# A change to a kernel

A Trainium2 kernel in raw Bass. Each change is traced through the code before it is run; then its result is given, and at the end why.

## The inputs

From the reference program:

~~~python
D_MODEL = 1024
BATCH = 1
SEQ = 1024
DEPTH = 1
CHUNK = 64
Q_BLOCK = 128
EPS = 1e-6
DA_HEADS = 4
DA_HEAD_DIM = 64
DA_V_DIM = 2 * DA_HEAD_DIM
DA_WIDTH = DA_HEADS * DA_V_DIM
ALIBI_MAX = 8.0
RET_HEADS = 4
RET_QK_DIM = 64
RET_V_DIM = 128
RET_WIDTH = RET_HEADS * RET_V_DIM
MIX_WIDTH = DA_WIDTH + RET_WIDTH
DA_Q_COLS = DA_HEADS * 2 * DA_HEAD_DIM
DA_K_COLS = DA_HEADS * 2 * DA_HEAD_DIM
DA_V_COLS = DA_WIDTH
RET_Q_COLS = RET_HEADS * RET_QK_DIM
RET_K_COLS = RET_HEADS * RET_QK_DIM
RET_V_COLS = RET_WIDTH
RET_G_COLS = RET_WIDTH
IN_COLS = DA_Q_COLS + DA_K_COLS + DA_V_COLS + RET_Q_COLS + RET_K_COLS + RET_V_COLS + RET_G_COLS
MOE_GROUPS = 4
MOE_EXPERTS_PER_GROUP = 8
MOE_EXPERTS = MOE_GROUPS * MOE_EXPERTS_PER_GROUP
MOE_TOP_K = 2
MOE_HIDDEN = 512
MOE_BLOCK = 128
N_MIXERS = 4
D_FF = 4 * D_MODEL
RMS_EPS = 1e-6
CONV_KERNEL = 31
SHORT_CONV = 3
FOX_HEADS = 16
FOX_HEAD_DIM = D_MODEL // FOX_HEADS
GLA_HEADS = 4
GLA_DK = D_MODEL // 2
GLA_DV = D_MODEL
def setup_inputs(seed=0):
    out = dict(first_inputs(seed))
    for name, value in second_inputs(seed + 1).items():
        if name != "x":
            out[name + "_2"] = value
    return out
def setup_inputs(seed=0):
    import zlib
    import numpy as np
    out = dict(_drawn_inputs(seed))
    spreads = {}
    factors = {'da_lambda_q2': 8.0,
     'router_group_b': 4.538,
     'router_expert_b': 3.091,
     'a_b_in_2': 4.532,
     'a_ln_b_2': 5.151,
     'a_b_out_2': 3.086}
    for name, (base, spread) in spreads.items():
        noise = np.random.default_rng([zlib.crc32(name.encode()), seed]).standard_normal(out[name].shape)
        drawn = base * np.exp(spread * noise) if base else spread * noise
        out[name] = __import__('jax').numpy.asarray(drawn.astype(out[name].dtype))
    for name, factor in factors.items():
        out[name] = (out[name] * factor).astype(out[name].dtype)
    return out
~~~

## The kernel

This version passes the check below. Parts that the changes do not touch are left out, as marked.

~~~python
import math
from contextlib import ExitStack
import numpy as np
import concourse.bass as bass
from concourse import mybir
F32 = mybir.dt.float32
F16 = mybir.dt.float16
BF16 = mybir.dt.bfloat16
I32 = mybir.dt.int32
ALU = mybir.AluOpType
ACT = mybir.ActivationFunctionType
AX = mybir.AxisListType
P = 128
S = 1024
D = 1024
TT = S // P
KT = D // P
NH = 4
DH = 64
DV = 128
CHUNK = 64
EPS = 1e-6
NE = 32
NG = 4
EG = NE // NG
HID = 512
DFF = 4 * D
TAPS = 31
LAMBDA_INIT = 0.8 - 0.6 * math.exp(-0.3 * 0)
WS = 64.0
IWS = 1.0 / WS
UC = 512
UK = 4
SLOTS = 4
BLK_MAX = NE + 15
NOVER = BLK_MAX - NE
PAD = TAPS - 1
DENSE_A = 16
def constants():
# ... lines 40 to 52 left out
    ar = lambda n: np.tile(np.arange(n, dtype=np.float64), (P, 1))
# ... lines 54 to 66 left out
RET_COLS = NH * P + NH * DH + NH * P + 2 * DV
M_ID, M_IO, M_IOB = 0, P, 2 * P
M_REV = M_IOB + BLK_MAX + 1
M_TOK = M_REV + NE
M_EPS = M_TOK + TT
M_ONE = M_EPS + 1
MISC_COLS = M_ONE + P
class Chain:
    def __init__(self, engine, sem, base=0):
        self.engine, self.sem, self.n, self.base = engine, sem, 0, base
    def done(self, instruction):
        self.n += 1
        instruction.then_inc(self.sem, 1)
        self.engine.wait_ge(self.sem, self.base + self.n)
def build(nc, a, out):
    with ExitStack() as ctx:
        def sb(name, cols, dt=F32, rows=P):
            return ctx.enter_context(nc.sbuf_tensor(name, [rows, cols], dt))
        def sem(name):
            return ctx.enter_context(nc.semaphore(name))
        H = sb("resid", TT * D)[:, :].rearrange("p (t d) -> p t d", t=TT)
        XTF = sb("xt", 2 * KT * S // 2)
        XH = XTF[:, 0:4096].bitcast(F16).rearrange("p (k t) -> p k t", k=KT)
        XL = XTF[:, 4096:8192].bitcast(F16).rearrange("p (k t) -> p k t", k=KT)
        stage = sb("stage", SLOTS * UK * UC)
        split = sb("split", SLOTS * 2 * UK * UC, F16)
        AR = sb("arena", 12288)
# ... lines 94 to 98 left out
        Z = sb("zone", 2304)
# ... lines 100 to 135 left out
        WORK = AR[:, 8192:12288]
# ... lines 137 to 142 left out
        XG = [XTF[:, 1024 * i:1024 * i + 1024] for i in range(2)]
# ... lines 144 to 147 left out
        YG = [[AR[:, 2048 * i + 1024 * k:2048 * i + 1024 * k + 1024] for k in range(2)] for i in range(4)]
        XO, XOT = XTF[:, 4096:5120], XTF[:, 5120:6144]
# ... lines 150 to 154 left out
        U = AR[:, 0:KT * (PAD + S)].rearrange("p (k t) -> p k t", k=KT)
# ... lines 156 to 165 left out
        xn_rows = nc.dram_tensor("xn_rows", (S, D), F32, kind="Internal").ap()
        y_rows = nc.dram_tensor("y_rows", ((BLK_MAX + 1) * P, D), F32, kind="Internal").ap()
        x2_rows = nc.dram_tensor("x2_rows", (TT, P, D), F32, kind="Internal").ap()
        PS = ctx.enter_context(nc.psum_tensor("ps", [P, 4, 512], F32))
        PT = ctx.enter_context(nc.psum_tensor("pt", [P, 4, 512], F32))
        def tpair(par):
            return PT[:, 2 * par:2 * par + 2, :].rearrange("p b (k c) -> p (b k) c", k=4)
        def wstage(s):
            return stage[:, s * 2048:(s + 1) * 2048] if s < SLOTS else AR[:, (s - 4) * 2048:(s - 3) * 2048]
        def whi(s):
            if s < SLOTS:
                return split[:, s * 4096:s * 4096 + 2048]
            return AR[:, 4096 + (s - 4) * 2048:4096 + (s - 4) * 2048 + 1024].bitcast(F16)
        def wlo(s):
            if s < SLOTS:
                return split[:, s * 4096 + 2048:(s + 1) * 4096]
            return AR[:, 4096 + (s - 4) * 2048 + 1024:4096 + (s - 3) * 2048].bitcast(F16)
        QR = AR[:, 0:2048].rearrange("p (t s) -> p t s", t=2)
        KR = AR[:, 2048:4096].rearrange("p (t s) -> p t s", t=2)
        VR = AR[:, 4096:8192].rearrange("p (t v) -> p t v", t=TT)
        SG = AR[:, 8192:12288].rearrange("p (t v) -> p t v", t=TT)
        Qh, Ql, Kh, Kl = [AR[:, 2048 * i:2048 * i + 2048].bitcast(F16).rearrange("p (h s) -> p h s", h=NH)
                          for i in range(4)]
        V = AR[:, 8192:12288].rearrange("p (t v) -> p t v", t=TT)
# ... lines 190 to 206 left out
        s_rsc = sem("ret_scores")
        s_rm = sem("ret_masked")
        s_rst = sem("ret_state")
        s_ro = sem("ret_out")
        s_rss = sem("ret_std")
# ... lines 212 to 293 left out
        def load_unit(eng, n):
            s, r = n % SLOTS, n // SLOTS
            if r:
                eng.wait_ge(s_wh[s], r)
                eng.wait_ge(s_wo[s], r)
            eng.dma_start(wstage(s), a["w_dense_a"][n]).then_inc(s_wl[s], 16)
        def split_hi(act, n):
            s, r = n % SLOTS, n // SLOTS
            act.wait_ge(s_wl[s], 16 * (r + 1))
            if r:
                g = last_group(n - SLOTS)
                act.wait_ge(s_full[g % 4], g // 4 + 1)
            nc.scalar.activation(whi(s), wstage(s), ACT.Copy, scale=WS).then_inc(s_wh[s], 1)
        def split_lo(dve, n):
            s, r = n % SLOTS, n // SLOTS
            dve.wait_ge(s_wh[s], r + 1)
            nc.vector.scalar_tensor_tensor(out=wlo(s), in0=wstage(s), scalar=WS, in1=whi(s),
                                           op0=ALU.mult, op1=ALU.subtract).then_inc(s_wo[s], 1)
        def product(pe, out_ap, lh, ll, rh, rl, start, stop):
            nc.tensor.matmul(out_ap, lh, rh, start=start, stop=False)
            nc.tensor.matmul(out_ap, lh, rl, start=False, stop=False)
            return nc.tensor.matmul(out_ap, ll, rh, start=False, stop=stop)
        def last_group(n):
            return 8 * (n // 2) + 7 if n < 12 else 62 + (n - 12) // 2
# ... lines 318 to 337 left out
        def norm_stats(act, ch, t):
            ch.done(nc.scalar.activation(junk[:, :], H[:, t, :], ACT.Square, accum_out=ss[:, t:t + 1]))
            nc.scalar.activation(std[:, t:t + 1], ss[:, t:t + 1], ACT.Sqrt, bias=eps, scale=1.0 / D)\
                .then_inc(s_std, 1)
        def xn_wait(dve, r, t):
            n = TT * r + t
            if n >= 2:
                dve.wait_ge(s_tr, n - 1)
        def norm_scale(dve, ch, r, t, nstd):
            dve.wait_ge(s_std, nstd)
            ch.done(nc.vector.reciprocal(rstd[:, t:t + 1], std[:, t:t + 1]))
            xn_wait(dve, r, t)
            nc.vector.scalar_tensor_tensor(out=xn[:, t % 2, :], in0=H[:, t, :], scalar=rstd[:, t:t + 1],
                                           in1=gb[:, :], op0=ALU.mult, op1=ALU.mult).then_inc(s_xn, 1)
        def transposes(pe, r, t, src):
            n = TT * r + t
            pe.wait_ge(s_xn, n + 1)
            if n >= 2:
                pe.wait_ge(s_xl, n - 1)
            for k in range(KT):
                i = nc.tensor.transpose(tpair(t % 2)[:, k, :], src(t, k), ident)
            i.then_inc(s_tr, 1)
        def xt_hi(act, r, t):
            act.wait_ge(s_tr, TT * r + t + 1)
            nc.scalar.activation(XH[:, :, t * P:(t + 1) * P], tpair(t % 2), ACT.Copy).then_inc(s_xh, 1)
        def xt_lo(dve, r, t):
            dve.wait_ge(s_xh, TT * r + t + 1)
            nc.vector.tensor_tensor(XL[:, :, t * P:(t + 1) * P], tpair(t % 2), XH[:, :, t * P:(t + 1) * P],
                                    ALU.subtract).then_inc(s_xl, 1)
        FM = [True, False, False, True, True, False]
        def chunk_groups(c):
            if c == 0:
                return [(4 * th + ft, ft, th) for th in range(2) for ft in range(4)]
            if FM[c]:
                return [(8 * c + 2 * ft + th, ft, th) for ft in range(4) for th in range(2)]
            return [(8 * c + t, 0, t) for t in range(TT)]
        def chunk_dest(c, ft, tk):
            tok = slice(tk * 512, tk * 512 + 512)
            return [lambda: (QR if ft < 2 else KR)[:, ft % 2, tok], lambda: VR[:, tk, :], lambda: SG[:, tk, :],
                    lambda: (Qh[:, ft, tok], Ql[:, ft, tok]), lambda: (Kh[:, ft, tok], Kl[:, ft, tok]), lambda: V[:, tk, :]][c]()
        CHUNK_SCALE = [IWS, IWS, IWS, IWS * DH ** -0.5, IWS, IWS]
        BLOCKS = [(h, i) for h in range(NH) for i in range(TT)]
        NB = len(BLOCKS)
        def aT(par):
            return XTF[:, 4096 + par * 1024:4096 + (par + 1) * 1024].rearrange("p (k q) -> p k q", k=KT)
        def PB(par, m):
            return XTF[:, (2 * par + m) * 1024:(2 * par + m + 1) * 1024]
        def SC(m):
            return PS[:, 2 * m:2 * m + 2, :].rearrange("p b c -> p (b c)")
        sT = [xn[:, 0, 0:512], xn[:, 0, 512:1024]]
        qd = [xn[:, 1, 0:512], xn[:, 1, 512:1024]]
        ktok = [junk[:, 256:512], junk[:, 512:768]]
        state = junk[:, 0:256]
        lam_in = AR[:, 10240:10496]
        lam_dot = AR[:, 10496:10624].rearrange("p (j d) -> p j d", j=2)
        BASE = [4, 4, 4, 4, 0, 0]
        def expert_load(sp, kind, e):
            s0 = {"up": 0, "gate": 2, "down": 4}[kind]
            for i in range(2):
                s = s0 + i
                if not (isinstance(e, int) and BASE[s] + e == 0):
                    sp.wait_ge(s_wh[s], BASE[s] + e)
                    sp.wait_ge(s_wo[s], BASE[s] + e)
                src = a["w_" + kind][bass.ds(2 * e + i, 1), :, :].rearrange("o p c -> (o p) c")
                sp.dma_start(wstage(s), src).then_inc(s_wl[s], 16)
        def expert_hi(act, s, e):
            act.wait_ge(s_wl[s], 16 * (BASE[s] + 1) + 16 * e)
            if not (isinstance(e, int) and e == 0):
                act.wait_ge([s_u, s_u, s_g, s_g, s_d[0], s_d[1]][s], e)
            nc.scalar.activation(whi(s), wstage(s), ACT.Copy, scale=WS).then_inc(s_wh[s], 1)
        def expert_lo(dve, s, e):
            dve.wait_ge(s_wh[s], BASE[s] + 1 + e)
            nc.vector.scalar_tensor_tensor(out=wlo(s), in0=wstage(s), scalar=WS, in1=whi(s),
                                           op0=ALU.mult, op1=ALU.subtract).then_inc(s_wo[s], 1)
        def expert_lo_pool(pool, e):
            s = 5
            pool.wait_ge(s_wh[s], BASE[s] + 1 + e)
            pool.sem_inc(s_seen, 1)
            nc.gpsimd.tensor_scalar(wstage(s), wstage(s), WS, None, ALU.mult).then_inc(s_sc, 1)
            pool.wait_ge(s_sc, e + 2)
            nc.gpsimd.tensor_tensor(wlo(s), wstage(s), whi(s), ALU.subtract).then_inc(s_wo[s], 1)
        def expert_product(pe, bank, s0, e, lh, ll, done, between=None):
            for i in range(2):
                s = s0 + i
                if i and between:
                    between()
                pe.wait_ge(s_wo[s], BASE[s] + 1 + e)
                for kk in range(UK):
                    k, c = i * UK + kk, slice(kk * UC, kk * UC + UC)
                    m = product(pe, bank, lh[:, k, :], ll[:, k, :], whi(s)[:, c], wlo(s)[:, c], k == 0, k == KT - 1)
            m.then_inc(done, 1)
        def overflow(eng, body):
            eng.wait_ge(s_slots, 1)
            n = eng.value_load(n_over, min_val=0, max_val=NOVER)
            with eng.If(n > 0):
                with eng.Fori(0, NOVER) as j:
                    with eng.If(j < n):
                        body(j)
        RB = BASE[0] + NE
        def load_b(sp, m):
            s, r = m % SLOTS, RB + m // SLOTS
            sp.wait_ge(s_wh[s], r)
            sp.wait_ge(s_wo[s], r)
            sp.dma_start(wstage(s), a["w_dense_b"][m]).then_inc(s_wl[s], 16)
        def last_group_b(m):
            return 77 + 16 * (m // 4) + m % 4 // 2 * 2 if m < 8 else 110 + (m - 8) // 2
        def hi_b(act, m):
            s, r = m % SLOTS, RB + m // SLOTS
            act.wait_ge(s_wl[s], 16 * (r + 1))
            if m >= SLOTS:
                g = last_group_b(m - SLOTS)
                act.wait_ge(s_full[g % 4], g // 4 + 1)
            nc.scalar.activation(whi(s), wstage(s), ACT.Copy, scale=WS).then_inc(s_wh[s], 1)
        def lo_b(dve, m):
            s, r = m % SLOTS, RB + m // SLOTS
            dve.wait_ge(s_wh[s], r + 1)
            nc.vector.scalar_tensor_tensor(out=wlo(s), in0=wstage(s), scalar=WS, in1=whi(s),
                                           op0=ALU.mult, op1=ALU.subtract).then_inc(s_wo[s], 1)
        def group_b(pe, g, units, feature_major, ft, tk):
            pe.wait_ge(s_free[g % 4], g // 4)
            for ui, m in enumerate(units):
                s, r = m % SLOTS, RB + m // SLOTS
                pe.wait_ge(s_wo[s], r + 1)
                for kk in range(UK):
                    k = ui * UK + kk
                    if feature_major:
                        c = slice(kk * UC + ft * P, kk * UC + ft * P + P)
                        t = slice(tk * 512, tk * 512 + 512)
                        i = product(pe, PS[:, g % 4, :], whi(s)[:, c], wlo(s)[:, c], XH[:, k, t], XL[:, k, t],
                                    k == 0, k == KT - 1)
                    else:
                        c = slice(kk * UC, kk * UC + UC)
                        t = slice(tk * P, tk * P + P)
                        i = product(pe, PS[:, g % 4, :], XH[:, k, t], XL[:, k, t], whi(s)[:, c], wlo(s)[:, c],
                                    k == 0, k == KT - 1)
            i.then_inc(s_full[g % 4], 1)
        RM = RB + 3
        G_MLP = 112 // 4
        NC = DFF // UC
        CONV_DVE = [(k, 0) for k in (0, 2, 3, 5, 6, 7)] + [(k, 1) for k in (0, 2, 3, 5)]
        CONV_ACT = [(1, 0), (1, 1), (4, 0), (4, 1), (7, 1), (6, 1)]
        GATED = [(k, th) for hf in range(2) for th in range(2) for k in range(4 * hf, 4 * hf + 4)]
        def gate_groups(p):
            if p not in (6, 7, 14, 15):
                return 64 + 2 * p, 65 + 2 * p
            return 64 + 2 * (p - p % 2) + p % 2, 66 + 2 * (p - p % 2) + p % 2
        def input_done(k, th):
            return GATED.index((k, th)) + 1
        def conv_in_group(g):
            for p, (k, th) in enumerate(GATED):
                if g in gate_groups(p):
                    return gate_groups(p).index(g), k, th
        def mlp_hi(act, s, c):
            act.wait_ge(s_wl[s], 16 * (RM + 1) + 16 * c)
            if isinstance(c, int) and c == 0:
                g = 110 + s // 2
                act.wait_ge(s_full[g % 4], g // 4 + 1)
            nc.scalar.activation(whi(s), wstage(s), ACT.Copy, scale=WS).then_inc(s_wh[s], 1)
        def mlp_lo(dve, s, c):
            dve.wait_ge(s_wh[s], RM + 1 + c)
            nc.vector.scalar_tensor_tensor(out=wlo(s), in0=wstage(s), scalar=WS, in1=whi(s),
                                           op0=ALU.mult, op1=ALU.subtract).then_inc(s_wo[s], 1)
        def mlp_chunks(eng, body):
            with eng.Fori(0, NC - 1) as c:
                body(c, False)
            body(NC - 1, True)
        def conv_wait(eng, x):
            if x in CONV_ACT:
                eng.wait_ge(s_ca, (TAPS - 1) * (CONV_ACT.index(x) + 1))
            else:
                eng.wait_ge(s_cd, CONV_ENDS.index(x) + 1)
        def HC(k, th):
            return H[:, 4 * th + k // 2, k % 2 * 512:k % 2 * 512 + 512]
        SUM_ORDER = [[0, 1, 2, 3, 4, 5, 6, 7], [0, 1, 2, 3, 4, 5, 7, 6]]
        SUM_PRODUCTS = [1, 1, 1, 1, 10, 2, 2, 2]
        squared = [gb[:, 512 * i:512 * i + 512] for i in range(2)]
        LN_POOL = [(), (2, 5, 7)]
        def ln_wait(eng, k, th):
            if k in LN_POOL[th]:
                eng.wait_ge(s_zp, LN_POOL[th].index(k) + 1)
            else:
                eng.wait_ge(s_z, KT * th + k + 1 - sum(x < k for x in LN_POOL[th]))
        def tap_schedule():
            left, opened, plan = list(CONV_DVE), [[], []], []
            turn = 0
            for p in list(range(len(GATED))) + [None]:
                now = len(GATED) if p is None else p + 1
                room = 10 ** 6 if p is None else TAP_ROOM.get(p, 14)
                taps_ = []
                while len(taps_) < room:
                    for x in [x for x in left if input_done(*x) <= now]:
                        if len(opened[x[1]]) < 3 - x[1]:
                            left.remove(x)
                            opened[x[1]].append((x[0], 0))
                    turn += 1
                    th = 0 if len(opened[0]) >= 2 else 1 if not opened[0] else turn % 2
                    if not opened[th]:
                        th = 1 - th
                    if not opened[th]:
                        break
                    k, j = opened[th].pop(0)
                    taps_.append((k, th, j))
                    if j + 1 < TAPS:
                        opened[th].append((k, j + 1))
                plan.append(taps_)
            return plan
        TAP_ROOM = {5: 12, 13: 12, 6: 5, 14: 5, 7: 10, 15: 3}
        LN_AFTER = 4
        seq = lambda text: [(w[0], int(w[1])) for w in (x.split(":") for x in text.split())]
        MLP_NORM_PE = seq("out:4 tr:0 tr:1 out:5 tr:2 tr:3 out:6 tr:4 out:7 tr:5 tr:6 tr:7")
        MLP_NORM_ACT = seq("stats:0 stats:1 stats:2 stats:3 hi:0 hi:1 stats:4 hi:2 hi:3 stats:5 hi:4 stats:6 hi:5 "
                           "unit:0 stats:7 unit:1 hi:6 hi:7 unit:2 unit:3")
        MLP_NORM_DVE = seq("norm:0 norm:1 out:4 lo:0 norm:2 lo:1 norm:3 out:5 lo:2 norm:4 lo:3 norm:5 out:6 lo:4 "
                           "norm:6 out:7 lo:5 unit:0 norm:7 unit:1 lo:6 lo:7 unit:2 unit:3")
        TAP_PLAN = tap_schedule()
        CONV_ENDS = [(k, th) for part in TAP_PLAN for k, th, j in part if j == TAPS - 1]
        def pairs(body, eng):
            for q in range(2):
                body(q, q, True, False)
            with eng.Fori(1, NE // 2 - 1) as k:
                for q in range(2):
                    body(2 * k + q, q, False, False)
            for q in range(2):
                body(NE - 2 + q, q, False, True)
        def first_dev(u):
            return max(1, 2 * u)
        def second_dev(u):
            return 2 * u + 3 if u < TT - 1 else 2 * TT
        off = [0]
        def work(n, *shape):
            v = WORK[:, off[0]:off[0] + n]
            off[0] += n
            if len(shape) == 2:
                return v.rearrange("p (a b) -> p a b", a=shape[0])
            if len(shape) == 3:
                return v.rearrange("p (a b c) -> p a b c", a=shape[0], b=shape[1])
            return v
        BIG = 1e38
        rL = work(TT * 36, TT, 36)
        rG, rE = rL[:, :, 0:NG], rL[:, :, NG:NG + NE]
        rgm, rgx = work(TT), work(TT)
        rgo = work(TT * NG, TT, NG)
        rex = work(TT * NG, TT, NG)
        rEm = work(TT * NE, TT, NE)
        rtmp = work(TT * NE, TT, NE)
        roh = [work(TT * NE, TT, NE) for _ in range(2)]
        rm = [work(TT), work(TT)]
        rix = work(2 * TT, 2, TT)
        rde, rgs = work(TT), work(TT)
        rM = work(TT * NE // 2).bitcast(BF16).rearrange("p (t e) -> p t e", t=TT)
        rex_t = work(1)
        rcmp = work(NE)
        rexb = work(P // 2).bitcast(BF16)
        rthr = work(8)
        rrank, rbq, rst_ = work(2 * TT, 2, TT), work(2 * TT, 2, TT), work(2 * TT, 2, TT)
        rblk, rpos, rv = work(2 * TT, 2, TT), work(2 * TT, 2, TT), work(2 * TT, 2, TT)
        rc7 = work(2 * TT * 7, 2 * TT, 7)
        rinc = work(NE)
        rov = work((NOVER + 1) * NE, NOVER + 1, NE)
        rbe = work(NOVER + 1)
        off[0] = 2700
        rA = work(2 * TT * P // 2).bitcast(F16).rearrange("p (n c) -> p n c", n=2 * TT)
        rB = junk[:, 0:TT * (BLK_MAX + 1)].bitcast(F16).rearrange("p (n c) -> p n c", n=2 * TT)
        def bc(ap, n):
            return ap.unsqueeze(2).to_broadcast([P, ap.shape[1], n])
        def router(dve, ch):
            V_ = nc.vector
            io, iob = misc[:, M_IO:M_IO + P], misc[:, M_IOB:M_IOB + BLK_MAX + 1]
            rev = misc[:, M_REV:M_REV + NE]
            tok = misc[:, M_TOK:M_TOK + TT]
            dve.wait_ge(s_lg, 1)
            ch.done(V_.scalar_tensor_tensor(
                out=rL, in0=PS[:, 0, 0:TT * 36].rearrange("p (t c) -> p t c", t=TT), scalar=IWS,
                in1=rb.unsqueeze(1).to_broadcast([P, TT, 36]), op0=ALU.mult, op1=ALU.add))
            ch.done(V_.tensor_reduce(rgm, rG, AX.X, ALU.max))
            ch.done(V_.tensor_tensor(rex, rG, bc(rgm, NG), ALU.subtract))
            V_.tensor_scalar(rgo, rex, 0.0, None, ALU.is_ge).then_inc(s_rd, 1)
            dve.wait_ge(s_rd, 1)
            ch.done(V_.tensor_tensor(rgo, rgo, rev[:, NE - NG:NE].unsqueeze(1).to_broadcast([P, TT, NG]), ALU.mult))
            ch.done(V_.tensor_reduce(rgx, rgo, AX.X, ALU.max))
            ch.done(V_.tensor_tensor(rgo, rgo, bc(rgx, NG), ALU.is_equal))
            rE4 = [rE[:, :, g * EG:(g + 1) * EG] for g in range(NG)]
            for g in range(NG):
                V_.tensor_tensor(rEm[:, :, g * EG:(g + 1) * EG], rE4[g], bc(rgo[:, :, g], EG), ALU.mult)
            ch.done(V_.tensor_scalar(rtmp[:, :, 0:NG], rgo, BIG, -BIG, ALU.mult, ALU.add))
            for g in range(NG):
                part = rEm[:, :, g * EG:(g + 1) * EG]
                i = V_.tensor_tensor(part, part, bc(rtmp[:, :, g], EG), ALU.add)
            ch.done(i)
            for k in range(2):
                if k:
                    ch.done(V_.scalar_tensor_tensor(out=rEm, in0=roh[0], scalar=-BIG, in1=rEm,
                                                    op0=ALU.mult, op1=ALU.add))
                ch.done(V_.tensor_reduce(rm[k], rEm, AX.X, ALU.max))
                ch.done(V_.tensor_tensor(roh[k], rEm, bc(rm[k], NE), ALU.is_ge))
                ch.done(V_.tensor_tensor(roh[k], roh[k], rev.unsqueeze(1).to_broadcast([P, TT, NE]), ALU.mult))
                ch.done(V_.tensor_reduce(rix[:, k, :], roh[k], AX.X, ALU.max))
                ch.done(V_.tensor_tensor(roh[k], roh[k], bc(rix[:, k, :], NE), ALU.is_equal))
            V_.tensor_tensor(rde, rm[1], rm[0], ALU.subtract).then_inc(s_rd, 1)
            ch.done(V_.tensor_scalar(rix, rix, -1.0, float(NE), ALU.mult, ALU.add))
            V_.tensor_tensor(rM, roh[0], roh[1], ALU.add).then_inc(s_rt, 1)
            dve.wait_ge(s_rx, 2)
            ch.done(V_.tensor_reduce(rgs, rex, AX.X, ALU.add))
            ch.done(V_.tensor_scalar(rm[0], rde, 1.0, None, ALU.add))
            ch.done(V_.tensor_tensor(rgs, rgs, rm[0], ALU.mult))
            ch.done(V_.reciprocal(wk[:, 0, :], rgs))
            ch.done(V_.tensor_tensor(wk[:, 1, :], wk[:, 0, :], rde, ALU.mult))
            dve.wait_ge(s_rp, 1)
            ch.done(V_.tensor_copy(rex_t[0:NE, :], PS[0:NE, 2, 0:1]))
            ch.done(V_.tensor_scalar(rcmp[0:NE, 0:7], io[0:NE, 1:8], float(P), rex_t[0:NE, :], ALU.mult, ALU.is_lt))
            ch.done(V_.tensor_reduce(rex_t[0:NE, :], rcmp[0:NE, 0:7], AX.X, ALU.add))
            V_.tensor_scalar(rexb[0:NE, :], misc[0:NE, M_ONE:M_ONE + P], rex_t[0:NE, :], None, ALU.mult)\
                .then_inc(s_rt, 1)
            for k in range(2):
                ch.done(V_.tensor_tensor(rtmp, PS[:, 1, 0:TT * NE].rearrange("p (t e) -> p t e", t=TT), roh[k],
                                         ALU.mult))
                ch.done(V_.tensor_reduce(rrank[:, k, :], rtmp, AX.X, ALU.add))
            ch.done(V_.tensor_scalar(rthr[:, 0:7], io[:, 1:8], float(P), None, ALU.mult))
            rank = rrank.rearrange("p k t -> p (k t)")
            ch.done(V_.tensor_tensor(rc7, bc(rank, 7), rthr[:, 0:7].unsqueeze(1).to_broadcast([P, 2 * TT, 7]),
                                     ALU.is_ge))
            ch.done(V_.tensor_reduce(rbq.rearrange("p k t -> p (k t)"), rc7, AX.X, ALU.add))
            ch.done(V_.scalar_tensor_tensor(out=rpos, in0=rbq, scalar=-float(P), in1=rrank,
                                            op0=ALU.mult, op1=ALU.add))
            dve.wait_ge(s_rp, 2)
            for k in range(2):
                ch.done(V_.tensor_tensor(rtmp, PS[:, 3, 0:NE].unsqueeze(1).to_broadcast([P, TT, NE]), roh[k],
                                         ALU.mult))
                ch.done(V_.tensor_reduce(rst_[:, k, :], rtmp, AX.X, ALU.add))
            ch.done(V_.tensor_copy(rinc, PS[:, 3, NE:2 * NE]))
            ch.done(V_.tensor_tensor(rv, rst_, rbq, ALU.add))
            ch.done(V_.tensor_tensor(rv, rv, rix, ALU.subtract))
            ch.done(V_.tensor_scalar(rblk, rbq, 0.0, None, ALU.is_gt))
            ch.done(V_.scalar_tensor_tensor(out=rv, in0=rv, scalar=float(NE - 1), in1=rblk,
                                            op0=ALU.add, op1=ALU.mult))
            ch.done(V_.tensor_tensor(rblk, rv, rix, ALU.add))
            V_.scalar_tensor_tensor(out=slot, in0=rblk, scalar=float(P), in1=rpos, op0=ALU.mult, op1=ALU.add)
            V_.tensor_tensor(rA, io.unsqueeze(1).to_broadcast([P, 2 * TT, P]),
                             bc(rpos.rearrange("p k t -> p (k t)"), P), ALU.is_equal)
            ch.done(V_.tensor_tensor(rB, iob.unsqueeze(1).to_broadcast([P, 2 * TT, BLK_MAX + 1]),
                                     bc(rblk.rearrange("p k t -> p (k t)"), BLK_MAX + 1), ALU.is_equal))
            for k in range(2):
                i = V_.tensor_tensor(rB[:, k * TT:(k + 1) * TT, :], rB[:, k * TT:(k + 1) * TT, :],
                                     bc(tok, BLK_MAX + 1), ALU.mult)
            i.then_inc(s_rt, 1)
            ch.done(V_.tensor_tensor(rov[0:1], rinc[0:1, :].unsqueeze(1).to_broadcast([1, NOVER + 1, NE]),
                                     iob[0:1, 0:NOVER + 1].unsqueeze(2).to_broadcast([1, NOVER + 1, NE]),
                                     ALU.is_le))
# ... lines 686 to 717 left out
            def body(e, q, first, last):
                expert_load(sp, "up", e)
                if first and q == 0:
                    expert_load(sp, "down", e)
                if not (last and q):
                    expert_load(sp, "gate", e + 1)
                if not (first and q == 0):
                    expert_load(sp, "down", e)
# ... lines 726 to 759 left out
            def body(c, last):
                for s in range(SLOTS):
                    sp.wait_ge(s_wh[s], RM + c)
                    sp.wait_ge(s_wo[s], RM + c)
                    src = a["w_mlp"][bass.ds(SLOTS * c + s, 1), :, :].rearrange("o p c -> (o p) c")
                    sp.dma_start(wstage(s), src).then_inc(s_wl[s], 16)
# ... lines 766 to 793 left out
            def gather(e, q):
                nc.gpsimd.tensor_copy(idx[q], tok_of[:, bass.ds(e, 1)]).then_inc(s_ix, 1)
                pool.wait_ge(s_ix, e + 1)
                pool.sem_inc(s_seen, 1)
                pool.indirect_dma_start(out=XG[q], out_offset=None, in_=xn_rows,
                                        in_offset=bass.IndirectOffsetOnAxis(ap=idx[q], axis=0))\
                    .then_inc(s_gx[q], 16)
            def store(e, q):
                pool.wait_ge(s_y[0], e + 1)
                pool.wait_ge(s_y[1], e + 1)
                dst = y_rows[bass.ds(e * P, P), :]
                pool.dma_start(dst, y[q]).then_inc(s_ys[q], 16)
# ... lines 806 to 810 left out
            def body(e, q, first, last):
                if not last:
                    pool.wait_ge(s_xt, e + 2)
                    gather(e + 3, 1 - q)
                if not (first and q == 0):
                    store(e - 1, 1 - q)
                if not last:
                    expert_lo_pool(pool, e + 1)
# ... lines 819 to 823 left out
            def over(j):
                nc.gpsimd.tensor_copy(idx[0], tok_of[:, bass.ds(j + NE, 1)]).then_inc(s_oix, 1)
                pool.wait_ge(s_oix, j + 1)
                pool.sem_inc(s_seen, 1)
                pool.indirect_dma_start(out=XO, out_offset=None, in_=xn_rows,
                                        in_offset=bass.IndirectOffsetOnAxis(ap=idx[0], axis=0)).then_inc(s_ox, 16)
                pool.wait_ge(s_oy, j + 1)
                pool.dma_start(y_rows[bass.ds((j + NE) * P, P), :], y[0]).then_inc(s_oys, 16)
                pool.wait_ge(s_oys, 16 * j + 16)
                pool.sem_inc(s_seen, 1)
# ... lines 834 to 861 left out
        def _(act):
# ... lines 863 to 910 left out
            def t_evac(b):
                par = b % 2
                act.wait_ge(s_at, b + 1)
                if b >= 2:
                    act.wait_ge(s_ao, b - 1)
                n = min(4, BLOCKS[b][1] + 1)
                nc.scalar.activation(aT(par)[:, 0:n, :], tpair(0)[:, 0:n, :], ACT.Copy).then_inc(s_aea, 1)
            def o_evac(b):
                h, i = BLOCKS[b]
                act.wait_ge(s_ao, b + 1)
                nc.scalar.activation(H[:, i, h * DV:(h + 1) * DV], PT[:, 2 + b % 2, 0:DV], ACT.Copy,
                                     scale=rows_rec[:, 2 * b:2 * b + 1])
                nc.scalar.activation(gb[:, b % 8 * DV:b % 8 * DV + DV], PT[:, 2 + b % 2, 0:DV],
                                     ACT.Square, scale=rows_rec[:, 2 * b:2 * b + 1],
                                     accum_out=ssA[:, h * TT + i:h * TT + i + 1]).then_inc(s_aoe, 1)
            for b in range(NB + 2):
                if b < NB:
                    W = P * (BLOCKS[b][1] + 1)
# ... lines 929 to 963 left out
            def xe_hi(e, q):
                act.wait_ge(s_xt, e + 1)
                nc.scalar.activation(xeh[q], tpair(0), ACT.Copy).then_inc(s_xeh, 1)
# ... lines 967 to 1022 left out
            def gated(g):
                i, k, th = conv_in_group(g)
                p = GATED.index((k, th))
                if p >= 2 and i == 0:
                    act.wait_ge(s_cu, p - 1)
                act.wait_ge(s_full[g % 4], g // 4 + 1)
                dst, fn = ((av, ACT.Identity), (sv, ACT.Sigmoid))[i]
                nc.scalar.activation(dst[p % 2], PS[:, g % 4, :], fn, bias=b_in[:, 8 * i + k:8 * i + k + 1],
                                     scale=IWS).then_inc(s_free[g % 4], 1)
# ... lines 1032 to 1048 left out
            def products(most, inputs=len(GATED)):
                for _ in range(most):
                    if todo and input_done(*CONV_ACT[todo[0][0]]) <= inputs:
                        product_tap(*todo.pop(0))
# ... lines 1053 to 1063 left out
            def squares(x):
                k, th = x
                while x in CONV_ACT and todo and todo[0][0] <= CONV_ACT.index(x):
                    products(1)
                conv_wait(act, x)
                q = KT * th + SUM_ORDER[th].index(k)
                if q >= 2:
                    act.wait_ge(s_st, q - 1)
                nc.scalar.activation(squared[q % 2], HC(k, th), ACT.Square).then_inc(s_sq, 1)
# ... lines 1073 to 1091 left out
            for m, k in enumerate(SUM_ORDER[0]):
                squares((k, 0))
                products(SUM_PRODUCTS[m])
            silus(0, 1)
            while todo:
# ... lines 1097 to 1132 left out
        def _(dve):
# ... lines 1134 to 1143 left out
            def lambdas():
                dve.wait_ge(s_const, 16 * 8)
                lam = lam_in.rearrange("p (j d) -> p j d", j=4)
                for j in range(2):
                    ch.done(nc.vector.tensor_tensor(lam_dot[:, j, :], lam[:, 2 * j, :], lam[:, 2 * j + 1, :], ALU.mult))
                nc.vector.tensor_reduce(lsum, lam_dot, AX.X, ALU.add).then_inc(s_lam, 1)
                dve.wait_ge(s_lx, 1)
                ch.done(nc.vector.tensor_tensor(neglam, lexp[:, 1:2], lexp[:, 0:1], ALU.subtract))
                ch.done(nc.vector.tensor_scalar(neglam, neglam, LAMBDA_INIT, None, ALU.subtract))
                ch.done(nc.vector.tensor_scalar(subg, subg, 1.0 - LAMBDA_INIT, None, ALU.mult))
# ... lines 1154 to 1192 left out
            def update(n):
                dve.wait_ge(s_ro, n + 1)
                if n == 0:
                    nc.vector.tensor_copy(state, PT[:, n % 2, 256:512]).then_inc(s_rst, 1)
                else:
                    ch.done(nc.vector.tensor_tensor(state, state, cdec, ALU.mult))
                    nc.vector.tensor_tensor(state, PT[:, n % 2, 256:512], state, ALU.add).then_inc(s_rst, 1)
            def mix(n):
                dve.wait_ge(s_rss, n + 1)
                ch.done(nc.vector.reciprocal(rst4, std4))
                for h in range(NH):
                    hs = slice(h * DV, (h + 1) * DV)
                    i = nc.vector.scalar_tensor_tensor(
                        out=H[:, n, 512 + h * DV:512 + (h + 1) * DV], in0=PT[:, 2 + n % 2, hs],
                        scalar=rst4[:, h:h + 1], in1=SG[:, n, hs], op0=ALU.mult, op1=ALU.mult)
                i.then_inc(s_rmix, 1)
# ... lines 1209 to 1218 left out
            for b in range(NB + 1):
                if b:
                    q, i = b - 1, BLOCKS[b - 1][1]
                    W = P * (i + 1)
# ... lines 1223 to 1229 left out
                if b < NB:
                    W = P * (BLOCKS[b][1] + 1)
# ... lines 1232 to 1281 left out
            def xe_lo(e, q):
                dve.wait_ge(s_xeh, e + 1)
                nc.vector.tensor_tensor(xel[q], tpair(0), xeh[q], ALU.subtract).then_inc(s_xel, 1)
# ... lines 1285 to 1320 left out
            def over(j):
                dve.wait_ge(s_os, j + 1)
                nc.vector.tensor_tensor(sO, PS[:, 0, :], sO, ALU.mult).then_inc(s_og, 1)
                dve.wait_ge(s_og, j + 1)
                dve.wait_ge(s_ou, 6 * j + 4)
                nc.vector.tensor_tensor(hO, PS[:, 1, :], sO, ALU.mult).then_inc(s_oh, 1)
# ... lines 1327 to 1362 left out
                    i = nc.vector.tensor_scalar(HC(k, th), U[:, k, t0:t0 + 512], cw[:, k, 0:1], cb[:, k:k + 1],
                                                ALU.mult, ALU.add)
                else:
                    dve.wait_ge(s_dve, nw[k, th])
                    i = nc.vector.scalar_tensor_tensor(out=HC(k, th), in0=U[:, k, t0:t0 + 512],
                                                       scalar=cw[:, k, j:j + 1], in1=HC(k, th),
                                                       op0=ALU.mult, op1=ALU.add)
                if j == TAPS - 1:
                    i.then_inc(s_cd, 1)
                else:
                    i.then_inc(s_dve, 1)
                    ch.n += 1
                    nw[k, th] = ch.n
            for p, (k, th) in enumerate(GATED):
                for g in gate_groups(p):
                    dve.wait_ge(s_free[g % 4], g // 4 + 1)
                nc.vector.tensor_tensor(U[:, k, PAD + th * 512:PAD + th * 512 + 512], av[p % 2], sv[p % 2], ALU.mult)\
                    .then_inc(s_cu, 1)
                for x in TAP_PLAN[p][0:3]:
                    tap(*x)
                if p in (7, 15):
                    for m in range(2):
                        lo_b(dve, p - 1 + m if p == 7 else 10 + m)
                for x in TAP_PLAN[p][3:]:
                    tap(*x)
                if p in (5, 13):
                    for m in range(2):
                        lo_b(dve, 4 + m + (p - 5) // 2)
            def out_tile(t, part):
                if part == 0:
                    dve.wait_ge(s_x[t], 48)
                    dve.wait_ge(s_bo, 16)
                    ch.done(nc.vector.tensor_tensor(H[:, t, :], H[:, t, :], bo, ALU.add))
                g, c = 96 + 2 * t + part, slice(part * 512, part * 512 + 512)
                dve.wait_ge(s_full[g % 4], g // 4 + 1)
                nc.vector.scalar_tensor_tensor(out=H[:, t, c], in0=PS[:, g % 4, :], scalar=IWS, in1=H[:, t, c],
                                               op0=ALU.mult, op1=ALU.add).then_inc(s_free[g % 4], 1)
            def layer_norm(th):
                hs = slice(th * 512, th * 512 + 512)
                dve.wait_ge(s_st, KT * (th + 1))
                ch.done(nc.vector.tensor_scalar(mean[:, hs], PT[:, 2 * th, :], 1.0 / D, None, ALU.mult))
                ch.done(nc.vector.tensor_tensor(var[:, hs], mean[:, hs], mean[:, hs], ALU.mult))
                nc.vector.scalar_tensor_tensor(out=var[:, hs], in0=PT[:, 2 * th + 1, :], scalar=1.0 / D,
                                               in1=var[:, hs], op0=ALU.mult, op1=ALU.subtract).then_inc(s_va, 1)
                mine = [k for k in range(KT) if k not in LN_POOL[th]]
                centred = {}
                def centre(k):
                    nc.vector.tensor_tensor(HC(k, th), HC(k, th), mean[:, hs], ALU.subtract).then_inc(s_dve, 1)
                    ch.n += 1
                    centred[k] = ch.n
                for k in mine[0:2]:
                    centre(k)
                dve.wait_ge(s_rd2, th + 1)
                nc.vector.reciprocal(rdev[:, hs], rdev[:, hs]).then_inc(s_rv, 1)
                dve.wait_ge(s_rv, th + 1)
                for k in range(KT + 2):
                    if k in mine:
                        dve.wait_ge(s_dve, centred[k])
                        nc.vector.tensor_tensor(HC(k, th), HC(k, th), rdev[:, hs], ALU.mult).then_inc(s_z, 1)
                        if mine.index(k) + 2 < len(mine):
                            centre(mine[mine.index(k) + 2])
                    if k >= 2:
                        q = KT * th + k - 2
                        dve.wait_ge(s_ch, q + 1)
                        nc.vector.tensor_tensor(XL[:, k - 2, hs], silu[q % 3], XH[:, k - 2, hs], ALU.subtract)\
                            .then_inc(s_cl, 1)
            rest = list(TAP_PLAN[-1])
            while any(th == 0 for _, th, _ in rest):
                tap(*rest.pop(0))
            for _ in range(LN_AFTER):
                tap(*rest.pop(0))
            layer_norm(0)
            for i in range(TT):
                for _ in range(7):
                    if rest:
                        tap(*rest.pop(0))
                out_tile(i // 2, i % 2)
            while rest:
                tap(*rest.pop(0))
            layer_norm(1)
            dve.wait_ge(s_gain, 80)
            for what, t in MLP_NORM_DVE:
                if what == "out":
                    out_tile(t, 0)
                    out_tile(t, 1)
                elif what == "norm":
                    norm_scale(dve, ch, 4, t, 4 * TT + 2 + t)
                elif what == "lo":
                    xt_lo(dve, 4, t)
                else:
                    mlp_lo(dve, t, 0)
            def body(c, last):
                for j in range(9):
                    if j < 8:
                        dve.wait_ge(s_free[j % 4], G_MLP + 6 * c + j // 4 + 1)
                        nc.vector.tensor_tensor(relu2[j % 2], relu[j % 2], relu[j % 2], ALU.mult).then_inc(s_relu, 1)
                    if j:
                        h = j - 1
                        dve.wait_ge(s_mh, 8 * c + j)
                        dve.wait_ge(s_relu, 8 * c + j)
                        nc.vector.tensor_tensor(HTl[:, h % 4, (h // 4) * 512:(h // 4) * 512 + 512], relu2[h % 2],
                                                HTh[:, h % 4, (h // 4) * 512:(h // 4) * 512 + 512], ALU.subtract)\
                            .then_inc(s_ml, 1)
                if not last:
                    for s in (0, 1):
                        mlp_lo(dve, s, c + 1)
                for j in range(8, 24):
                    t, n = (j - 8) // 2, j % 2
                    hs = slice(n * 512, n * 512 + 512)
                    dve.wait_ge(s_full[j % 4], G_MLP + 6 * c + j // 4 + 1)
                    nc.vector.scalar_tensor_tensor(out=H[:, t, hs], in0=PS[:, j % 4, :], scalar=IWS, in1=H[:, t, hs],
                                                   op0=ALU.mult, op1=ALU.add).then_inc(s_free[j % 4], 1)
                if not last:
                    for s in (2, 3):
                        mlp_lo(dve, s, c + 1)
            mlp_chunks(dve, body)
        @block.tensor
        def _(pe):
            pe.wait_ge(s_misc, 16)
            from_xn = lambda t, k: xn[:, t % 2, k * P:(k + 1) * P]
            for t in range(TT // 2):
                transposes(pe, 0, t, from_xn)
            def chunk(c):
                gs = chunk_groups(c)
                for g, ft, tk in gs:
                    if c == 0:
                        pe.wait_ge(s_xl, TT if tk else TT // 2)
                    group(pe, g, (2 * c, 2 * c + 1), FM[c], ft, tk)
                    if g < TT // 2:
                        transposes(pe, 0, TT // 2 + g, from_xn)
                if c == 0:
                    pe.wait_ge(s_const, 16 * 8)
            for c in range(3):
                chunk(c)
            for b in range(4):
                pe.wait_ge(s_free[b], 6)
            def scores(n):
                par, blk = n % 2, slice(n * P, (n + 1) * P)
                if n >= 2:
                    pe.wait_ge(s_rm, n - 1)
                    pe.wait_ge(s_rst, n - 1)
                for h in range(NH):
                    t, r = h // 2, slice(DH * (h % 2), DH * (h % 2) + DH)
                    nc.tensor.matmul(PS[:, 2 * par + h % 2, t * P:(t + 1) * P], KR[r, t, blk], QR[r, t, blk],
                                     start=True, stop=True)
                for t in range(2):
                    i = nc.tensor.transpose(PT[:, par, t * P:(t + 1) * P], KR[:, t, blk], ident)
                i.then_inc(s_rsc, 1)
            def outputs(n):
                par = n % 2
                pe.wait_ge(s_rm, n + 1)
                if n:
                    pe.wait_ge(s_rst, n)
                for h in range(NH):
                    t, r0 = h // 2, DH * (h % 2)
                    nc.tensor.matmul(PT[r0:r0 + DH, par, 256 + t * DV:256 + (t + 1) * DV], ktok[par][:, h * DH:(h + 1) * DH],
                                     VR[:, n, h * DV:(h + 1) * DV], start=True, stop=True)
                if n >= 2:
                    pe.wait_ge(s_rmix, n - 1)
                for h in range(NH):
                    t, j = h // 2, 2 * (h % 2) + h // 2
                    o = PT[:, 2 + par, h * DV:(h + 1) * DV]
                    i = nc.tensor.matmul(o, sT[par][:, j * P:(j + 1) * P], VR[:, n, h * DV:(h + 1) * DV],
                                         start=True, stop=n == 0)
                    if n:
                        i = nc.tensor.matmul(o, qd[par][:, h * P:(h + 1) * P], state[:, t * DV:(t + 1) * DV],
                                             start=False, stop=True)
                i.then_inc(s_ro, 1)
            for n in range(TT + 1):
                if n < TT:
                    scores(n)
                if n:
                    outputs(n - 1)
            for c in range(3, 6):
                if c == 3:
                    pe.wait_ge(s_rm, TT)
                    pe.wait_ge(s_rst, TT)
                    pe.wait_ge(s_rmix, TT)
                chunk(c)
            for b in range(4):
                pe.wait_ge(s_free[b], 12)
            def att_scores(b):
                h, i = BLOCKS[b]
                W = P * (i + 1)
                qs = slice(i * P, (i + 1) * P)
                for m in range(2):
                    r = slice(m * DH, (m + 1) * DH)
                    if b:
                        pe.wait_ge(s_ae, 2 * (b - 1) + m + 1)
                    for c0 in range(0, W, 512):
                        n = min(512, W - c0)
                        o = SC(m)[:, c0:c0 + n]
                        diag = c0 + n == W
                        ks = slice(c0, c0 + n)
                        nc.tensor.matmul(o, Qh[r, h, qs], Kh[r, h, ks], start=True, stop=False)
                        nc.tensor.matmul(o, Qh[r, h, qs], Kl[r, h, ks], start=False, stop=False)
                        nc.tensor.matmul(o, Ql[r, h, qs], Kh[r, h, ks], start=False, stop=False)
                        j = nc.tensor.matmul(o, pos_q[:, h, :], pos_k[:, S - W + c0:S - W + c0 + n],
                                             start=False, stop=not diag)
                        if diag:
                            j = nc.tensor.matmul(SC(m)[:, W - P:W], identb, corr[:, h, :], start=False, stop=True)
                    j.then_inc(s_as, 1)
            def att_transposes(b):
                i = BLOCKS[b][1]
                pe.wait_ge(s_aa, b + 1)
                if b:
                    pe.wait_ge(s_aea, b)
                    pe.wait_ge(s_aed, late(b))
                for k in range(i + 1):
                    j = nc.tensor.transpose(tpair(0)[:, k, :], PB(b % 2, 0)[:, k * P:(k + 1) * P], ident)
                j.then_inc(s_at, 1)
            def late(b):
                return sum(1 for q in range(b) if BLOCKS[q][1] >= 4)
            def att_out(b):
                h, i = BLOCKS[b]
                pe.wait_ge(s_aea, b + 1)
                pe.wait_ge(s_aed, late(b + 1))
                if b >= 2:
                    pe.wait_ge(s_aoe, b - 1)
                for k in range(i + 1):
                    j = nc.tensor.matmul(PT[:, 2 + b % 2, 0:DV], aT(b % 2)[:, k, :], V[:, k, h * DV:(h + 1) * DV],
                                         start=k == 0, stop=k == i)
                j.then_inc(s_ao, 1)
            for b in range(NB + 2):
                if b < NB:
                    att_scores(b)
                if 1 <= b <= NB:
                    att_transposes(b - 1)
                if b >= 2:
                    att_out(b - 2)
            mixed = lambda t, k: xn[:, t % 2, k * P:(k + 1) * P] if k < 4 else H[:, t, k * P:(k + 1) * P]
            for t in range(2):
                transposes(pe, 1, t, mixed)
            for t in range(TT + 2):
                if t < TT:
                    pe.wait_ge(s_xl, TT + t + 1)
                    for c in range(2):
                        g = 48 + 2 * t + c
                        group(pe, g, (12 + 2 * c, 13 + 2 * c), False, 0, t)
                        if g < 51:
                            for u in range(2):
                                transposes(pe, 1, 2 * (g - 47) + u, mixed)
                if t >= 2:
                    transposes(pe, 2, t - 2, from_xn)
            pe.wait_ge(s_rws, 1)
            pe.wait_ge(s_xl, 3 * TT)
            for b in range(4):
                pe.wait_ge(s_free[b], 16)
            for t in range(TT):
                for k in range(KT):
                    tk, c = slice(t * P, (t + 1) * P), slice(k * 36, k * 36 + 36)
                    i = product(pe, PS[:, 0, t * 36:(t + 1) * 36], XH[:, k, tk], XL[:, k, tk], rwh[:, c], rwl[:, c],
                                k == 0, k == KT - 1)
            i.then_inc(s_lg, 1)
            pe.wait_ge(s_rt, 1)
            for t in range(TT):
                for j in range(t + 1):
                    nc.tensor.matmul(PS[:, 1, t * NE:(t + 1) * NE], tri if j == t else onesb, rM[:, j, :],
                                     start=j == 0, stop=j == t)
            for j in range(TT):
                i = nc.tensor.matmul(PS[0:NE, 2, 0:1], rM[:, j, :], onesb[:, 0:1], start=j == 0, stop=j == TT - 1)
            i.then_inc(s_rp, 1)
            pe.wait_ge(s_rt, 2)
            nc.tensor.matmul(PS[:, 3, 0:NE], rexb[0:NE, :], tri[0:NE, 0:NE], start=True, stop=True)
            nc.tensor.matmul(PS[:, 3, NE:2 * NE], rexb[0:NE, :], tri[0:NE, 0:NE], start=True, stop=False)
            nc.tensor.matmul(PS[:, 3, NE:2 * NE], rexb[0:NE, :], identb[0:NE, 0:NE], start=False, stop=True)\
                .then_inc(s_rp, 1)
            pe.wait_ge(s_rt, 3)
            for n in range(2 * TT):
                i = nc.tensor.matmul(PS[:, 0, 0:BLK_MAX + 1], rA[:, n, :], rB[:, n, :],
                                     start=n == 0, stop=n == 2 * TT - 1)
            i.then_inc(s_rp, 1)
            def x_transposes(e, q):
                pe.wait_ge(s_gx[q], 16 * (e // 2 + 1) if isinstance(e, int) else 8 * (e - q) + 16)
                if not (isinstance(e, int) and e == 0):
                    pe.wait_ge(s_xel, e)
                for k in range(KT):
                    i = nc.tensor.transpose(tpair(0)[:, k, :], XG[q][:, k * P:(k + 1) * P], ident)
                i.then_inc(s_xt, 1)
            pe.wait_ge(s_slots, 1)
            for q in range(2):
# ... lines 1644 to 1646 left out
            def h_transposes(e, very_first):
                pe.wait_ge(s_h, e + 1)
                if not very_first:
                    pe.wait_ge(s_hl, e)
                for k in range(4):
                    i = nc.tensor.transpose(PS[:, 3, k * P:(k + 1) * P], hbuf[:, k * P:(k + 1) * P], ident)
                i.then_inc(s_ht, 1)
# ... lines 1654 to 1719 left out
            def sums(th):
                for n, k in enumerate(SUM_ORDER[th]):
                    conv_wait(pe, (k, th))
                    nc.tensor.matmul(PT[:, 2 * th, :], ones, HC(k, th), start=n == 0, stop=n == KT - 1)
                    pe.wait_ge(s_sq, KT * th + n + 1)
                    nc.tensor.matmul(PT[:, 2 * th + 1, :], ones, squared[n % 2], start=n == 0, stop=n == KT - 1)\
                        .then_inc(s_st, 1)
            def out_groups(t):
                pe.wait_ge(s_cl, KT if t < TT // 2 else 2 * KT)
                for c in range(2):
                    group_b(pe, 96 + 2 * t + c, (8 + 2 * c, 9 + 2 * c), False, 0, t)
# ... lines 1731 to 1767 left out
def unit_layout(w):
    k, n = w.shape
    u = w.reshape(k // (UK * P), UK, P, n // UC, UC).transpose(3, 0, 2, 1, 4)
    return u.reshape(-1, P, UK * UC)
def by_channel(v):
    return v.reshape(-1, P).T
def expert_layout(w):
    return np.concatenate([unit_layout(v) for v in w])
def kernel(**inputs):
# ... lines 1777 to 1782 left out
    NCH = DFF // UC
# ... lines 1784 to 1809 left out
    for name, value in arrays.items():
        value = np.ascontiguousarray(value)
        sent["in_" + name] = value
        aps[name] = nc.dram_tensor("in_" + name, value.shape, mybir.dt.from_np(value.dtype),
                                   kind="ExternalInput").ap()
    out = nc.dram_tensor("out_0", (S, D), F32, kind="ExternalOutput").ap()
# ... lines 1816 to 1819 left out
~~~

## The check

Each version is built for the chip and then run in the instruction-level simulator with its race detector on. The run must end, and the outputs must be finite and agree with the reference within bounds. A version can fail by a data race, a semaphore race, a deadlock, NaN or inf, wrong values, a read of memory that it has not written, or a refusal by the build. The simulator fills memory that was never written with NaN and refuses most reads of bytes that still belong to an earlier tile. The race detector takes semaphore waits and drains, with what follows from them, as order. Queue order serves between TensorE's matmuls and transposes, except in the row-tile case below; on another engine it does not order a compute instruction's write after an earlier compute instruction's read, whatever the distance. It also counts as data races, when nothing orders them, two engines on one PSUM bank and 32-partition quadrant, reads included; two matmuls from different row tiles of one tiling mode into one bank and quadrant; and two Pool instructions in which different Q7 cores both read or both write the same 16 partitions, the cores being counted from each operand's start partition. A wait on an engine's compute instruction covers its earlier compute instructions. Most reads of SBUF or PSUM bytes last written under another tensor's name are refused, padding included.

## Change 1, to the kernel above

~~~diff
--- before.py
+++ after.py
@@ -509,7 +509,7 @@
         def HC(k, th):
             return H[:, 4 * th + k // 2, k % 2 * 512:k % 2 * 512 + 512]
         SUM_ORDER = [[0, 1, 2, 3, 4, 5, 6, 7], [0, 1, 2, 3, 4, 5, 7, 6]]
-        SUM_PRODUCTS = [1, 1, 1, 1, 10, 2, 2, 2]
+        SUM_PRODUCTS = [1, 1, 1, 6, 6, 2, 2, 3]
         squared = [gb[:, 512 * i:512 * i + 512] for i in range(2)]
         LN_POOL = [(), (2, 5, 7)]
         def ln_wait(eng, k, th):
@@ -1500,7 +1500,6 @@
                 par, blk = n % 2, slice(n * P, (n + 1) * P)
                 if n >= 2:
                     pe.wait_ge(s_rm, n - 1)
-                    pe.wait_ge(s_rst, n - 1)
                 for h in range(NH):
                     t, r = h // 2, slice(DH * (h % 2), DH * (h % 2) + DH)
                     nc.tensor.matmul(PS[:, 2 * par + h % 2, t * P:(t + 1) * P], KR[r, t, blk], QR[r, t, blk],
~~~

### Trace

1. The diff has two hunks.
   - Hunk 1 alters `SUM_PRODUCTS` from `[1, 1, 1, 1, 10, 2, 2, 2]` to `[1, 1, 1, 6, 6, 2, 2, 3]`. It sets how many `product_tap` calls ScalarE makes after each `squares((k, 0))`, touching `todo`, `squared`, `s_sq` and `s_ca`.
   - Hunk 2 deletes `pe.wait_ge(s_rst, n - 1)` from `scores(n)`. It touches PSUM `PS[:, 2 * par + h % 2]` and `PT[:, par, 0:256]`, with semaphores `s_rst`, `s_rm` and `s_rsc`.

2. Hunk 1, counts. The old sum is 20 and the new one 22, so two more pops come before `silus(0, 1)`. `products` guards with `if todo and input_done(...) <= inputs`, and the default `inputs` is 16, the largest value that `input_done` returns. Any remainder is taken by `while todo:`. No tap is lost or doubled by the change of counts.

3. Hunk 1, order. Does moving products earlier starve something?
   - After m=3 (k=3) five more products are issued, and after m=4 (k=4) four fewer.
   - `squares((4, 0))` already drains entries with `todo[0][0] <= 2` before its `conv_wait`, so the products needed by `HC(4, 0)` still precede its square.
   - The `s_sq` increments keep their order: q = 0..7, with `act.wait_ge(s_st, q - 1)` from q=2. PE answers each in `sums(0)` through `s_st`.
   - The body of `product_tap` is left out, so any wait in it is unseen. On the printed lines this is a shift in pace only.

4. Hunk 2, what the deleted wait ordered. On DVE, `update(n)` runs `dve.wait_ge(s_ro, n + 1)`, reads `PT[:, n % 2, 256:512]` and increments `s_rst`. On PE, `scores(n)` transposes `KR[:, t, blk]` into `PT[:, par, t * P:(t + 1) * P]`, which is columns 0:256 of the same index `par`. `PT` is `[P, 4, 512]` F32, so each index holds 2048 bytes per partition: exactly one bank. The columns are disjoint, but the bank is shared and both accesses span all 128 partitions.

5. First trips of the PE loop: scores(0), scores(1), outputs(0), scores(2), outputs(1), scores(3), outputs(2).
   - n=0 and n=1 never had the wait.
   - At n=2, par=0, the remaining wait is `s_rm >= 1`. The preceding `outputs(0)` waited for `s_rm >= 1` too, and has no `s_rst` wait since `if n:` is false.
   - `outputs(0)` ends with `i.then_inc(s_ro, 1)`. That releases `update(0)`, which copies `PT[:, 0, 256:512]`.
   - PE, without waiting for `s_rst` to reach 1, goes on to scores(2) and its transposes into `PT[:, 0, 0:256]`.

6. Could `s_rm` imply `update(0)`? The body of `masked` is left out. But `outputs(0)` itself needs `s_rm >= 1` before it can produce `s_ro` = 1, and `update(0)` needs that `s_ro`. The increment that lets scores(2) through therefore happens before `update(0)` can start, and cannot carry its completion. The final `pe.wait_ge(s_rm, TT)` fits one increment per n.

7. Middle and last trips.
   - For n=3, `outputs(1)` supplies only `s_rst >= 1`, that is `update(0)`. The transposes into bank `PT[:, 1]` need `update(1)`, the second increment.
   - For n=7, `outputs(5)` supplies `s_rst >= 5`, while `update(5)` brings the value to 6.
   - In general the wait in `outputs(n - 2)` is one short of the deleted `n - 1`, and the wait in `outputs(n - 1)` comes after `scores(n)`.
   - `outputs(n - 2)` does wait `s_rmix >= n - 3` from n=4, which is older still: `mix(n - 4)`. That cannot finish an update which depends on the present `outputs(n - 2)`.

8. Does anything else separate them? Queue order covers TensorE against TensorE, except in the row-tile case, not TensorE against VectorE. The Trainium skill's PSUM page says the hardware does not arbitrate here: a TensorE write and a VectorE read in one bank and quadrant raise a collision even at disjoint columns. The state matmuls in `outputs` keep `pe.wait_ge(s_rst, n)`, so `state` itself stays ordered.

9. Remaining risks of hunk 2. Removing a wait adds no cycle, and `s_rst` keeps its one incrementing function, `update`, so no ambiguous wait appears. No operand changed, so no legality question arises.

10. Weighing. Hunk 1 looks harmless on the printed lines. Hunk 2 leaves the transposes of `scores(2)` unordered with the read in `update(0)` on bank `PT[:, 0]`, and the same holds for each later n. It is met in the retention loop, well before the convolution code of hunk 1. The forecast is a data race, as a PSUM bank conflict between PE and DVE.

Verdict before the run: it fails with a data race (chance of passing: 3 in 100).

### Result

The version failed with a data race.

~~~text
PsumBankConflict: PSUM bank conflict (core 0): DVE READ(pt) and the earlier PE WRITE(pt) both use PSUM bank 4, partitions 0-31, and nothing orders them: the earlier instruction is PE instruction #666 and engine DVE is only synchronized with PE instructions through #660.
Prior Instruction I-6381 :  PE Matmult out=[dt.float32@pt_set+128:[[2048, 128], [1, 128]]] in=[dt.float32@misc_set:[[473, 128], [1, 128]], dt.float32@arena_set+3328:[[12288, 128], [1, 128]]] start_tensor_calc=True stop_tensor_calc=True is_transpose=True tile_size=(128, 128) tile_position=(0, 0)  update:S[ret_scores]++1
Current Instruction I-3352 : DVE TensorCopy wait:S[ret_out]>=1 out=[dt.float32@junk_set:[[1024, 128], [1, 256]]] in=[dt.float32@pt_set+256:[[2048, 128], [1, 256]]]  update:S[ret_state]++1
~~~

## Trying a fix

Steps 4 to 6 found it: PE #666 is `scores(2)`'s second transpose (`pt_set+128`, `arena_set+3328`); DVE's TensorCopy, waiting `ret_out` >= 1, is `update(0)`, and PT index 0 is bank 4. The `s_rst` wait belongs before the transposes; the score matmuls write PS, covered by `s_rm`.

~~~diff
--- before.py
+++ after.py
@@ -1505,4 +1505,6 @@
                     nc.tensor.matmul(PS[:, 2 * par + h % 2, t * P:(t + 1) * P], KR[r, t, blk], QR[r, t, blk],
                                      start=True, stop=True)
+                if n >= 2:
+                    pe.wait_ge(s_rst, n - 1)
                 for t in range(2):
                     i = nc.tensor.transpose(PT[:, par, t * P:(t + 1) * P], KR[:, t, blk], ident)
~~~

From n=2 the transposes now wait for `update(n - 2)`, which needs only the earlier `outputs(n - 2)`, so no cycle arises. The four matmuls write PS after `s_rm`, on which `outputs` already relies for `sT`, made from those scores. The remaining risk is hunk 1: 22 products before `silus(0, 1)`, with `product_tap` left out, could hide a second fault. A pass is likely. Chance of passing: 92 in 100.

The patched version passed the check.

The patched version passed on the simulator (not run on a chip). The patch cures the fault and leaves the score matmuls of `scores(n)` ahead of its `s_rst` wait; their cover by `s_rm` rests on the left-out `masked`. "needs only the earlier `outputs(n - 2)`" is false: `update` also follows earlier DVE work. Hunk 1 passed too, untested alone.

## Why change 1 failed

The deciding rule stands in the check and in the Trainium skill's PSUM page: two engines on one bank and 32-partition quadrant need order, even at disjoint columns. Before the change, `pe.wait_ge(s_rst, n - 1)` in `scores(n)` supplied it. By that page the chip does not arbitrate; overlap raises `PSUM_COLLISION` and mostly spoils the read, so a chip is exposed too (not run).

The trace in hindsight. The forecast was right, and by the real cause. Steps 4 and 5 decided it, and both hold.

Step 3 left open the body of `product_tap`, and step 6 noted that `masked` is left out but argued from the threshold that `outputs(0)` shares. The failing run settles step 6's doubt: no hidden order covers the pair. That run stopped in the retention loop and did not test hunk 1's new counts. The patched version kept them and passed, so they hid no second fault there, though no run tested them alone.

To carry over. When a semaphore wait is removed ahead of an engine's accesses to PSUM, check which reads and writes by another engine in the same bank and quadrant it ordered before them, even at disjoint columns, and whether any remaining wait still gives that order.
